# A change to a kernel

A Trainium2 kernel in Tile. Each change is traced through the code before it is run; then its result is given, and at the end why.

## The inputs

From the reference program:

~~~python
D_MODEL = 1024
BATCH = 1
SEQ = 1024
DEPTH = 1
CHUNK = 64
N_BRANCH = 3
BRANCH_WIDTH = D_MODEL // 2
POOL_WINDOWS = (2, 4, 8, 16)
N_POOL_GROUPS = len(POOL_WINDOWS)
POOL_GROUP = BRANCH_WIDTH // N_POOL_GROUPS
CONV_K = 3
SB_HEAD_DIM = 64
SB_HEADS = BRANCH_WIDTH // SB_HEAD_DIM
Q_BLOCK = 128
RMS_EPS = 1e-6
IN_SIZES = (BRANCH_WIDTH,) * 10 + (N_BRANCH * D_MODEL,)
N_IN = sum(IN_SIZES)
kernel_name = "hybrid_pool_conv_stickbreak_block"
_drawn_inputs = setup_inputs
def setup_inputs(seed: int = 0) -> dict:
    key = jax.random.key(seed)
    ks = jax.random.split(key, 10)
    f32 = jnp.float32
    x = jax.random.normal(ks[0], (BATCH, SEQ, D_MODEL), f32)
    pre_norm_g = 1.0 + 0.05 * jax.random.normal(ks[1], (DEPTH, D_MODEL), f32)
    w_in = jax.random.normal(ks[2], (DEPTH, D_MODEL, N_IN), f32) * D_MODEL ** -0.5
    pool_w = jax.random.normal(ks[3], (DEPTH, N_POOL_GROUPS, POOL_GROUP, POOL_GROUP), f32) * POOL_GROUP ** -0.5
    pool_scale = 1.0 + 0.1 * jax.random.normal(ks[4], (DEPTH, BRANCH_WIDTH), f32)
    conv_w = jax.random.normal(ks[5], (DEPTH, CONV_K, BRANCH_WIDTH), f32) * CONV_K ** -0.5
    conv_b = 0.01 * jax.random.normal(ks[6], (DEPTH, BRANCH_WIDTH), f32)
    w_branch = jax.random.normal(ks[7], (DEPTH, N_BRANCH, BRANCH_WIDTH, D_MODEL), f32) * BRANCH_WIDTH ** -0.5
    w_out = jax.random.normal(ks[8], (DEPTH, D_MODEL, D_MODEL), f32) * D_MODEL ** -0.5
    post_norm_g = 1.0 + 0.05 * jax.random.normal(ks[9], (DEPTH, D_MODEL), f32)
    return {"x": x, "pre_norm_g": pre_norm_g, "w_in": w_in, "pool_w": pool_w,
            "pool_scale": pool_scale, "conv_w": conv_w, "conv_b": conv_b,
            "w_branch": w_branch, "w_out": w_out, "post_norm_g": post_norm_g}
def setup_inputs(seed=0):
    import zlib
    import numpy as np
    out = dict(_drawn_inputs(seed))
    spreads = {}
    factors = {'conv_b': 8.0}
    for name, (base, spread) in spreads.items():
        noise = np.random.default_rng([zlib.crc32(name.encode()), seed]).standard_normal(out[name].shape)
        drawn = base * np.exp(spread * noise) if base else spread * noise
        out[name] = __import__('jax').numpy.asarray(drawn.astype(out[name].dtype))
    for name, factor in factors.items():
        out[name] = (out[name] * factor).astype(out[name].dtype)
    return out
~~~

## The kernel

This version passes the check below.

~~~python
from contextlib import ExitStack
import concourse.bass as bass
import concourse.tile as tile
from concourse import mybir
from concourse.masks import make_identity
from concourse._compat import with_exitstack
F32 = mybir.dt.float32
F32R = mybir.dt.float32r
AF = mybir.ActivationFunctionType
ALU = mybir.AluOpType
PSUM = bass.MemoryType.PSUM
P = 128
D = 1024
S = 1024
KB = D // P
HALF = 512
BW = 512
NB = BW // P
EPS = 1e-6
MASKED = -2.0 ** 60
WINDOWS = (2, 4, 8, 16)
PAD = 16
(POOL_V, POOL_G, CONV_X, CONV_GB, CONV_GC, CONV_G, SB_Q, SB_K, SB_V, SB_G, MERGE) = (4 * i for i in range(11))
HALVES = (slice(0, HALF), slice(HALF, S))
TOP, BOT = slice(0, 64), slice(64, P)
def f32(ap):
    return ap.bitcast(F32)
@with_exitstack
def hybrid_block_kernel(ctx, tc, x, g_pre, w_in, pool_w, pool_scale, conv_w, conv_b, w_branch, w_out, g_post, out):
    nc = tc.nc
    op = lambda name, bufs, **kw: ctx.enter_context(tc.tile_pool(name=name, bufs=bufs, **kw))
    const = op("const", 1)
    ps_g = op("ps_g", 3, space=PSUM)
    wraw = op("wraw", 3)
    wsp = op("wsp", 3)
    bigp = op("big", KB)
    def h_tiles(name):
        return [[bigp.tile([P, 4, HALF], F32R, tag="big", name=f"{name}{kh}_{t}") for t in range(2)] for kh in range(2)]
    hh, hl = h_tiles("hh"), h_tiles("hl")
    def block_halves(blocks):
        return [w_in[b, kh] for b in blocks for kh in range(2)]
    order = []
    for blocks in ([SB_K, SB_V], [SB_V + 1, SB_K + 1, SB_Q + 1], [SB_V + 2, SB_K + 2, SB_Q + 2],
                   [SB_G, SB_V + 3, SB_K + 3, SB_Q + 3], [SB_G + 1, SB_G + 2, SB_G + 3]):
        order += block_halves(blocks)
    ready = []
    def split(raw, hi, lo, eng):
        nc.scalar.copy(hi, raw)
        eng.tensor_tensor(out=lo, in0=raw, in1=f32(hi), op=ALU.subtract)
    def weight(raw, eng):
        hi = wsp.tile([P, HALF], F32R, tag="hi", name="w_hi")
        lo = wsp.tile([P, HALF], F32R, tag="lo", name="w_lo")
        split(raw, hi, lo, eng)
        return hi, lo
    def loaded(src, eng):
        raw = wraw.tile([P, HALF], F32, tag="raw", name="w_raw")
        nc.sync.dma_start(raw, src)
        return weight(raw, eng)
    def stationary():
        for n, src in enumerate(order):
            yield loaded(src, nc.vector if n < 4 else nc.gpsimd)
        first = plan[0][1]
        for kh in range(2):
            yield loaded(w_in[first[0], kh], nc.gpsimd)
        for d in range(KB):
            yield loaded(w_branch[2 * KB + d], nc.vector)
        for what, n in plan:
            if what == "branch":
                yield loaded(w_branch[n], nc.gpsimd)
            else:
                yield from pair_parts(n, n is first)
    source = stationary()
    def next_w(ahead=2):
        while len(ready) < 1 + ahead:
            got = next(source, None)
            if got is None:
                break
            ready.append(got)
        return ready.pop(0)
    plan = [("pair", (POOL_G + g, POOL_V + g)) for g in range(NB)]
    for c in range(NB):
        plan += [("pair", (CONV_X + c, CONV_GC + c)), ("pair", (CONV_GB + c, CONV_G + c))]
    for b in (2, 0, 1):
        for d in range(0, KB, 2):
            plan.append(("pair", (MERGE + b * KB + d, MERGE + b * KB + d + 1)))
            if b == 0 or b == 1 and d < 4:
                plan += [("branch", b * KB + d), ("branch", b * KB + d + 1)]
    plan += [("branch", KB + d) for d in range(4, KB)]
    held = {}
    def pair_parts(pair, first):
        a = {}
        for key, n, kh in (("11", pair[0], 0), ("21", pair[1], 0), ("22", pair[1], 1), ("12", pair[0], 1)):
            a[key] = held["raw"].tile([P, HALF], F32, tag="raw", name="s_raw")
            nc.sync.dma_start(a[key], w_in[n, kh])
        def total(a, b, how):
            o = held["sum"].tile([P, HALF], F32, tag="s", name="s")
            nc.vector.tensor_tensor(out=o, in0=a, in1=b, op=how)
            return o
        if not first:
            yield weight(a["11"], nc.gpsimd)
        s1 = total(a["21"], a["22"], ALU.add)
        s2 = total(s1, a["11"], ALU.subtract)
        yield weight(s2, nc.vector if first else nc.gpsimd)
        if not first:
            yield weight(a["12"], nc.gpsimd)
        yield weight(total(a["11"], a["21"], ALU.subtract), nc.gpsimd)
        yield weight(s1, nc.gpsimd)
        yield weight(a["22"], nc.gpsimd)
        yield weight(total(a["12"], s2, ALU.subtract), nc.gpsimd)
    expo = const.tile([P, 4], F32, name="expo")
    nc.gpsimd.memset(expo, -0.5)
    warm = const.tile([P, 1], F32, name="warm")
    nc.scalar.activation(warm, expo[:, 0:1], AF.Sigmoid)
    ident = const.tile([P, P], F32, name="ident")
    make_identity(nc, ident)
    ones = const.tile([P, 1], F32, name="ones")
    nc.gpsimd.memset(ones, 1.0)
    zeros = const.tile([P, 1], mybir.dt.bfloat16, name="zeros")
    ident_r = const.tile([P, P], F32R, name="ident_r")
    mask_r = const.tile([P, P], F32R, name="mask_r")
    pscale_sb = const.tile([P, NB], F32, name="pscale_sb")
    convw_sb = const.tile([P, NB, 3], F32, name="convw_sb")
    convb_sb = const.tile([P, NB], F32, name="convb_sb")
    rcnt = const.tile([P, 4, PAD], F32, name="rcnt")
    cnt = const.tile([P, PAD], F32, name="cnt")
    def load_small():
        nc.vector.memset(zeros, 0.0)
        nc.scalar.copy(ident_r, ident)
        future = wraw.tile([P, HALF], F32, tag="raw", name="future")[:, 0:P]
        nc.vector.memset(future, 0.0)
        nc.gpsimd.affine_select(out=future, in_=future, pattern=[[-1, P]], compare_op=ALU.is_gt, fill=MASKED, base=0,
                                channel_multiplier=1)
        nc.scalar.copy(mask_r, future)
        nc.sync.dma_start(pscale_sb, pool_scale)
        nc.sync.dma_start(convw_sb, conv_w)
        nc.sync.dma_start(convb_sb, conv_b)
        for t in range(PAD):
            nc.gpsimd.memset(cnt[:, t:t + 1], float(t + 1))
        for gi, w in enumerate(WINDOWS):
            nc.vector.tensor_scalar(out=rcnt[:, gi, :], in0=cnt, scalar1=float(w), scalar2=None, op0=ALU.min)
            nc.vector.reciprocal(out=rcnt[:, gi, :], in_=rcnt[:, gi, :])
    def half_block(ps, ws, t):
        n = 0
        for k in range(KB):
            hi, lo = ws[k // 4]
            a = slice(k % 4 * P, (k % 4 + 1) * P)
            for l, r in ((hi, hh), (hi, hl), (lo, hh)):
                nc.tensor.matmul(ps, l[:, a], r[k // 4][t][:, k % 4, :], start=(n == 0), stop=(n == 3 * KB - 1))
                n += 1
            yield k
    def block(post):
        ws = [next_w(), next_w()]
        for t in range(2):
            ps = ps_g.tile([P, HALF], F32, tag="g", name="g_ps")
            for k in half_block(ps, ws, t):
                if k == KB - 1:
                    post(t, ps)
                yield
    def run(gen):
        for _ in gen:
            pass
    def evict(o, ps, t):
        if t == 0:
            nc.scalar.copy(o, ps)
        else:
            nc.vector.tensor_copy(o, ps)
    def copy_into(o):
        return lambda t, ps: evict(o[:, HALVES[t]], ps, t)
    y_sb = []
    ysb_stack = ExitStack()
    ysb_pool = ysb_stack.enter_context(tc.tile_pool(name="ysb", bufs=4))
    qk_stack = ExitStack()
    qkp = qk_stack.enter_context(tc.tile_pool(name="qk", bufs=3))
    def tmp_tile():
        return qkp.tile([P, S], F32, tag="tmp", name="tmp", bufs=2)
    ops = {}
    def part(tag, name, **kw):
        return qkp.tile([P, S], F32R, tag=tag, name=name, **kw)
    def sub(o, a, b):
        nc.vector.tensor_tensor(out=o, in0=a, in1=f32(b), op=ALU.subtract)
    def k_parts(p):
        def post(t, ps):
            ts = HALVES[t]
            if t == 0:
                ops["k", p] = [(part("k", "khi"), part("kl", "klo", bufs=3)) for _ in range(2)]
            for side, other, (hi, lo) in zip((TOP, BOT), (BOT, TOP), ops["k", p]):
                nc.scalar.copy(hi[side, ts], ps[side, :])
                sub(lo[side, ts], ps[side, :], hi[side, ts])
                nc.scalar.copy(hi[other, ts], ps[side, :])
                nc.scalar.copy(lo[other, ts], f32(lo[side, ts]))
        return post
    def q_parts(p):
        def post(t, ps):
            ts = HALVES[t]
            if t == 0:
                ops["q", p] = [part("q", "qa"), part("q", "qb")]
            for side, other, q in zip((TOP, BOT), (BOT, TOP), ops["q", p]):
                nc.scalar.copy(q[side, ts], ps[side, :])
                sub(q[other, ts], ps[side, :], q[side, ts])
        return post
    with tc.tile_pool(name="xp", bufs=1) as xp, tc.tile_pool(name="ps_s", bufs=2, space=PSUM) as ps_s:
        g_bc = xp.tile([P, D], F32, tag="g", name="g_bc")
        nc.scalar.dma_start(g_bc, g_pre.broadcast_to([P, D]))
        xns = []
        def normed(i):
            xt = xp.tile([P, D], F32, tag="xt", name="xt", bufs=8)
            nc.sync.dma_start(xt, x[i * P:(i + 1) * P, :])
            junk = xp.tile([P, D], F32, tag="junk", name="junk")
            ssq = xp.tile([P, 1], F32, tag="ssq", name="ssq", bufs=4)
            nc.scalar.activation(junk, xt, AF.Square, accum_out=ssq)
            var = xp.tile([P, 1], F32, tag="var", name="var", bufs=4)
            nc.vector.tensor_scalar(out=var, in0=ssq, scalar1=1.0 / D, scalar2=EPS, op0=ALU.mult, op1=ALU.add)
            r = xp.tile([P, 1], F32, tag="rstd", name="rstd", bufs=4)
            nc.gpsimd.tensor_tensor(out=r, in0=var, in1=expo[:, 0:1], op=ALU.pow)
            nc.vector.scalar_tensor_tensor(out=xt, in0=xt, scalar=r, in1=g_bc, op0=ALU.mult, op1=ALU.mult)
            xns.append(xt)
        def transposed(i):
            ts = slice(i % 4 * P, (i % 4 + 1) * P)
            for kh in range(2):
                tp = ps_s.tile([P, 4, P], F32, tag="xtp", name="xtp", bufs=4)
                for j in range(4):
                    k = 4 * kh + j
                    nc.tensor.transpose(tp[:, j, :], xns[i][:, k * P:(k + 1) * P], ident)
                hi, lo = hh[kh][i // 4][:, :, ts], hl[kh][i // 4][:, :, ts]
                nc.scalar.copy(hi, tp)
                nc.vector.tensor_tensor(out=lo, in0=tp, in1=f32(hi), op=ALU.subtract)
        for i in range(4):
            normed(i)
        first_w = [next_w(0), next_w(0)]
        for i in range(4):
            transposed(i)
        for i in range(4, 8):
            normed(i)
        q_w = qkp.tile([P, 2, S], F32R, tag="vc", name="q_w", bufs=1)
        second_w = []
        for kh, ks in enumerate(HALVES):
            raw = wraw.tile([P, HALF], F32, tag="raw", name="w_raw")
            nc.sync.dma_start(raw, w_in[SB_Q, kh])
            split(raw, q_w[:, 0, ks], q_w[:, 1, ks], nc.gpsimd)
            second_w.append((q_w[:, 0, ks], q_w[:, 1, ks]))
        blocks = list(zip((first_w, second_w), (k_parts(0), q_parts(0))))
        for t in range(2):
            for ws, post in blocks:
                ps = ps_g.tile([P, HALF], F32, tag="g", name="g_ps")
                run(half_block(ps, ws, t))
                if t == 0 and post is blocks[0][1]:
                    for i in range(4, 8):
                        transposed(i)
                post(t, ps)
    load_small()
    def silu_block(s):
        def post(t, ps):
            nc.scalar.activation(s[:, HALVES[t]], ps, AF.Sigmoid)
            nc.vector.tensor_tensor(out=s[:, HALVES[t]], in0=ps, in1=s[:, HALVES[t]], op=ALU.mult)
        return block(post)
    with tc.tile_pool(name="au", bufs=3) as au, \
            tc.tile_pool(name="wt", bufs=3) as wtp, tc.tile_pool(name="ps_z", bufs=2, space=PSUM) as ps_z, \
            tc.tile_pool(name="ps_w", bufs=2, space=PSUM) as ps_w, \
            tc.tile_pool(name="ps_o", bufs=1, space=PSUM) as ps_o:
        def k_block(p):
            yield from block(k_parts(p))
        def q_block(p):
            yield from block(q_parts(p))
        def v_block(p):
            t = tmp_tile()
            yield from block(copy_into(t))
            ops["vt", p] = t
            if p == 0:
                v_split(0)
        def v_split(p):
            t = ops["vt", p]
            vc = qkp.tile([P, KB, 2, P], F32R, tag="vc", name="vc", bufs=1)
            for b in range(2):
                tp = ps_w.tile([P, 4, 2, 64], F32, tag="tp", name="tp")
                for j in range(4):
                    tok = (4 * b + j) * P
                    nc.tensor.transpose(tp[:, j].rearrange("p a b -> p (a b)"), t[:, tok:tok + P], ident)
                js = slice(4 * b, 4 * b + 4)
                for s in range(2):
                    h_at, l_at = (TOP, BOT) if s == 0 else (BOT, TOP)
                    nc.scalar.copy(vc[:, js, s, h_at], tp[:, :, s, :])
                    sub(vc[:, js, s, l_at], tp[:, :, s, :], vc[:, js, s, h_at])
            ops["v", p] = vc
        def g_block(p):
            s = tmp_tile()
            yield from silu_block(s)
            ops["g", p] = s
            if p < 3:
                nc.gpsimd.tensor_tensor(out=y_sb[p], in0=y_sb[p], in1=s, op=ALU.mult)
        def fillers(p):
            gens = ([v_block(0), v_block(1), k_block(1), q_block(1)], [v_block(2), k_block(2), q_block(2)],
                    [g_block(0), v_block(3), k_block(3), q_block(3)], [g_block(1), g_block(2), g_block(3)])[p]
            for g in gens:
                yield from g
        def logits(p, s, i):
            n = (i + 1) * P
            q = ops["q", p][s]
            k, kl = ops["k", p][s]
            qs = slice(i * P, n)
            sp = au.tile([P, S], F32, tag="sp", name="sp", bufs=4)
            sn = au.tile([P, S], F32, tag="sn", name="sn", bufs=2)
            mid = (i + 1) // 2 * P if n > HALF else 0
            for c0, c1 in ((mid, n), (0, mid)):
                if c0 == c1:
                    continue
                w = c1 - c0
                z = ps_z.tile([P, HALF], F32, tag="z", name="z")
                nc.tensor.matmul(z[:, :w], q[:, qs], k[:, c0:c1], start=True, stop=False)
                if c1 == n:
                    nc.tensor.matmul(z[:, w - P:w], ident_r, mask_r, start=False, stop=False)
                nc.tensor.matmul(z[:, :w], q[:, qs], kl[:, c0:c1], start=False, stop=True)
                nc.scalar.activation(sn[:, c0:c1], z[:, :w], AF.Sigmoid, scale=-0.125)
                nc.scalar.activation(sp[:, c0:c1], z[:, :w], AF.Sigmoid, scale=0.125)
            rev = sn[:, 0:n][:, ::-1]
            nc.vector.tensor_tensor_scan(out=rev, data0=rev, data1=zeros.to_broadcast([P, n]), initial=1.0, op0=ALU.mult,
                                         op1=ALU.max)
            nc.gpsimd.tensor_tensor(out=sp[:, 0:n - 1], in0=sp[:, 0:n - 1], in1=sn[:, 1:n], op=ALU.mult)
            ops["w", p, s, i] = sp
        def transposes(p, s, i):
            sp = ops.pop(("w", p, s, i))
            key = ("wt", p, s, i // 2)
            wh, wl = ops.setdefault(key, ([], []))
            qsub = slice((i % 2) * P, (i % 2) * P + P)
            for c, j0 in enumerate(range(0, i + 1, 4)):
                j1 = min(i + 1, j0 + 4)
                m = j1 - j0
                if c >= len(wh):
                    wh.append(wtp.tile([P, 4, 2 * P], F32R, tag="wh", name="wh"))
                    wl.append(wtp.tile([P, 4, 2 * P], F32R, tag="wl", name="wl"))
                tp = ps_w.tile([P, 4, P], F32, tag="tp", name="tp")
                for j in range(j0, j1):
                    nc.tensor.transpose(tp[:, j - j0, :], sp[:, j * P:(j + 1) * P], ident)
                nc.scalar.copy(wh[c][:, 0:m, qsub], tp[:, 0:m, :])
                sub(wl[c][:, 0:m, qsub], tp[:, 0:m, :], wh[c][:, 0:m, qsub])
        def values(p, s, i):
            wh, wl = ops.pop(("wt", p, s, i // 2))
            vc = ops["v", p]
            rows, other = (BOT, TOP) if s else (TOP, BOT)
            if len(y_sb) <= p:
                y_sb.append(ysb_pool.tile([P, S], F32, tag="ysb", name="ysb"))
            o = ps_o.tile([P, 2 * P], F32, tag="o", name="o")
            for j in range(i + 1):
                cs = slice(0, 2 * P) if j < i else slice(P, 2 * P)
                for wt in (wl, wh):
                    nc.tensor.matmul(o[:, cs], vc[:, j, s, :], wt[j // 4][:, j % 4, cs],
                                     start=(j == 0 and wt is wl), stop=(j == i and wt is wh))
            low = au.tile([P, 2 * P], F32, tag="low", name="low", bufs=2)
            nc.scalar.copy(low[rows, :], o[other, :])
            nc.vector.tensor_tensor(out=y_sb[p][rows, (i - 1) * P:(i + 1) * P], in0=o[rows, :], in1=low[rows, :], op=ALU.add)
        steps = [(p, s, i) for p in range(4) for s in range(2) for i in range(KB)]
        LAG = 3
        AHEAD = 6
        fill = None
        for n in range(len(steps) + LAG + 1):
            if n < len(steps):
                p, s, i = steps[n]
                at = 8 * s + i
                if at == 0:
                    if fill is not None:
                        run(fill)
                    fill = fillers(p)
                    total = (64, 48, 64, 48)[p]
                    used = AHEAD
                    for _ in range(AHEAD):
                        next(fill, None)
                logits(p, s, i)
            else:
                at = 15
            if p == 3:
                done = total * (8 * s + i + 1 + max(0, n - len(steps) + 1)) // (16 + LAG)
            else:
                done = total * (at + 1) // 16
            quota = max(0, done - used)
            used += quota
            for _ in range(quota // 2):
                next(fill, None)
            if 0 <= n - LAG < len(steps):
                transposes(*steps[n - LAG])
            for _ in range(quota - quota // 2):
                next(fill, None)
            m = n - LAG - 1
            if m >= 0 and steps[m][2] % 2 == 1:
                values(*steps[m])
                if steps[m][1:] == (1, KB - 1) and steps[m][0] < 3:
                    v_split(steps[m][0] + 1)
        run(fill)
        for ts in HALVES:
            nc.vector.tensor_tensor(out=y_sb[3][:, ts], in0=y_sb[3][:, ts], in1=ops["g", 3][:, ts], op=ALU.mult)
    qk_stack.close()
    def pool_of(name, bufs, **kw):
        stack = ExitStack()
        return stack.enter_context(tc.tile_pool(name=name, bufs=bufs, reuse_waits="tile", **kw)), stack.close
    dram = op("dram", 1, space=bass.MemoryType.DRAM)
    def kept(name, n):
        return [dram.tile([P, S], F32, tag=f"{name}{i}", name=f"{name}{i}") for i in range(n)]
    proj_d, gp_d, gc_d, yp_d, yc_d = kept("proj", KB), kept("gp", KB), kept("gc", KB), kept("yp", NB), kept("yc", NB)
    def split_y(y, pool):
        hi = pool.tile([P, S], F32R, tag="yhi", name="yhi")
        lo = pool.tile([P, S], F32R, tag="ylo", name="ylo")
        split(y, hi, lo, nc.vector)
        return hi, lo
    def branch_proj(ys, weights, post, banks):
        whi, wlo = weights
        for t in range(2):
            pp = banks.tile([P, HALF], F32, tag="pp", name="pp")
            n = 0
            for k in range(NB):
                a = slice(k * P, (k + 1) * P)
                yh, yl = ys[k]
                for l, r in ((wlo, yh), (whi, yl), (whi, yh)):
                    nc.tensor.matmul(pp, l[:, a], r[:, HALVES[t]], start=(n == 0), stop=(n == 3 * NB - 1))
                    n += 1
            post(HALVES[t], pp)
    ps_p = op("ps_p", 3, space=PSUM)
    tpool, close_t = pool_of("quarters", 6, side="right")
    (b11, b12), (b21, b22) = [[(hh[kh][t], hl[kh][t]) for t in range(2)] for kh in range(2)]
    def quarter(name):
        return tuple(tpool.tile([P, 4, HALF], F32R, tag="t", name=f"{name}{x}") for x in "hl")
    t1, t2, t3 = quarter("t1"), quarter("t2"), quarter("t3")
    t4 = b12
    stp, close_stp = pool_of("stp", 2, side="right")
    ysp, close_ysp = pool_of("ysp", 4, side="right")
    def build_quarters(j):
        def temp():
            return stp.tile([P, HALF], F32, tag="q", name="q", bufs=6)
        def whole(b):
            o = temp()
            nc.vector.tensor_tensor(out=o, in0=f32(b[0][:, j, :]), in1=f32(b[1][:, j, :]), op=ALU.add)
            return o
        def minus(a, b, q):
            o = temp()
            nc.vector.tensor_tensor(out=o, in0=a, in1=b, op=ALU.subtract)
            split(o, q[0][:, j, :], q[1][:, j, :], nc.vector)
            return o
        f12, f22 = whole(b12), whole(b22)
        d1 = minus(f12, whole(b11), t1)
        d2 = minus(f22, d1, t2)
        minus(f22, f12, t3)
        minus(whole(b21), d2, t4)
    def product(b):
        hi, lo = next_w()
        at_g = turn[0] % 5 < 3
        bank = ps_g.tile([P, HALF], F32, tag="g", name="g_ps") if at_g else held["q"].tile([P, HALF], F32, tag="q", name="q_ps")
        turn[0] += 1
        n = 0
        for j in range(4):
            a = slice(j * P, (j + 1) * P)
            for l, r in ((hi, b[0]), (hi, b[1]), (lo, b[0])):
                nc.tensor.matmul(bank, l[:, a], r[:, j, :], start=(n == 0), stop=(n == 11))
                n += 1
        return bank
    turn = [0]
    early = []
    early += [product(b11), product(b21)]
    y_parts = [split_y(y, ysp) for y in y_sb]
    ysb_stack.close()
    held["raw"] = op("sraw", 5, reuse_waits="tile")
    held["sum"] = op("ssum", 3, reuse_waits="tile")
    for d in range(KB):
        o = stp.tile([P, S], F32, tag="o", name="proj")
        branch_proj(y_parts, next_w(), lambda ts, pp: nc.scalar.copy(o[:, ts], pp), ps_p)
        nc.sync.dma_start(proj_d[d], o)
        if d % 2 == 0:
            build_quarters(d // 2)
    close_ysp()
    close_stp()
    tmps, close_tmps = pool_of("tmps", 1, side="right")
    held["q"] = op("ps_q", 2, space=PSUM, reuse_waits="tile")
    def run_pair(fin0, fin1, mid=None):
        m1, u2, u3 = [tmps.tile([P, HALF], F32, tag=t, name=t) for t in ("m1", "u2", "u3")]
        p1, p2 = early or (product(b11), None)
        nc.scalar.copy(m1, p1)
        if p2 is not None:
            fin0(0, p2, m1)
            early.clear()
        added(u2, product(t2), m1)
        if p2 is None:
            fin0(0, product(b21), m1)
        added(u3, product(t3), u2)
        m5 = product(t1)
        added(u2, m5, u2)
        fin1(1, m5, u3)
        fin1(0, product(t4), u3)
        if mid is not None:
            mid()
        fin0(1, product(b22), u2)
    def added(o, ps, add):
        nc.vector.tensor_tensor(out=o, in0=ps, in1=add, op=ALU.add)
    def copy_fin(o):
        return lambda t, ps, add: added(o[:, HALVES[t]], ps, add)
    def gate_fin(g):
        def fin(t, ps, add):
            o = g[:, HALVES[t]]
            added(o, ps, add)
            nc.scalar.activation(o, o, AF.Sigmoid)
        return fin
    def summed(ps, add):
        u = gpool.tile([P, HALF], F32, tag="pr", name="u", bufs=2)
        added(u, ps, add)
        return u
    def silu_fin(s):
        def fin(t, ps, add):
            u = summed(ps, add)
            nc.scalar.activation(s[:, HALVES[t]], u, AF.Sigmoid)
            nc.vector.tensor_tensor(out=s[:, HALVES[t]], in0=u, in1=s[:, HALVES[t]], op=ALU.mult)
        return fin
    def times_fin(o):
        def fin(t, ps, add):
            u = summed(ps, add)
            nc.vector.tensor_tensor(out=o[:, HALVES[t]], in0=u, in1=o[:, HALVES[t]], op=ALU.mult)
        return fin
    def padded(pool, tag, bufs=1):
        return pool.tile([P, PAD + S], F32, tag=tag, name=tag, bufs=bufs)
    def conv_branch(pool, mid):
        for c in range(NB):
            xc = padded(pool, "pb2")[:, PAD:]
            z = padded(pool, "pb0")
            nc.vector.memset(z[:, 0:PAD], 0.0)
            run_pair(copy_fin(xc), copy_fin(z[:, PAD:]), mid if c == 0 else None)
            nc.vector.tensor_tensor(out=z[:, PAD:], in0=z[:, PAD:], in1=xc, op=ALU.mult)
            acc = padded(pool, "pb1")[:, PAD:]
            nc.vector.tensor_scalar(out=acc, in0=z[:, PAD - 2:PAD - 2 + S], scalar1=convw_sb[:, c, 0:1],
                                    scalar2=convb_sb[:, c:c + 1], op0=ALU.mult, op1=ALU.add)
            for j in (1, 2):
                nc.vector.scalar_tensor_tensor(out=acc, in0=z[:, PAD - 2 + j:PAD - 2 + j + S], scalar=convw_sb[:, c, j:j + 1],
                                               in1=acc, op0=ALU.mult, op1=ALU.add)
            s = gpool.tile([P, S], F32, tag="g", name="sig")
            run_pair(times_fin(acc), silu_fin(s))
            nc.vector.tensor_tensor(out=s, in0=acc, in1=s, op=ALU.mult)
            nc.sync.dma_start(yc_d[c], s)
    def pool_branch(pool):
        raw = wraw.tile([P, HALF], F32, tag="raw", name="pw")
        pw_hi = pool.tile([P, HALF], F32R, tag="pwh", name="pwh", bufs=1)
        pw_lo = pool.tile([P, HALF], F32R, tag="pwl", name="pwl", bufs=1)
        nc.sync.dma_start(raw, pool_w)
        split(raw, pw_hi, pw_lo, nc.vector)
        def mix(gi, s, ph, pl):
            a = slice(gi * P, (gi + 1) * P)
            for t in range(2):
                mx = ps_p.tile([P, HALF], F32, tag="pp", name="mx")
                for n, (l, r) in enumerate(((pw_lo, ph), (pw_hi, pl), (pw_hi, ph))):
                    nc.tensor.matmul(mx, l[:, a], r[:, HALVES[t]], start=(n == 0), stop=(n == 2))
                nc.vector.scalar_tensor_tensor(out=s[:, HALVES[t]], in0=mx, scalar=pscale_sb[:, gi:gi + 1],
                                               in1=s[:, HALVES[t]], op0=ALU.mult, op1=ALU.mult)
            nc.sync.dma_start(yp_d[gi], s)
        last = None
        for gi, w in enumerate(WINDOWS):
            v, nxt, spare = padded(pool, "v", 2), padded(pool, "pb1"), padded(pool, "pb2")
            cur = v
            for b_ in (v, nxt, spare):
                nc.vector.memset(b_[:, 0:PAD], 0.0)
            s = gpool.tile([P, S], F32, tag="g", name="sig")
            run_pair(silu_fin(s), copy_fin(v[:, PAD:]), last)
            sh = 1
            while sh < w:
                nc.vector.tensor_tensor(out=nxt[:, PAD:], in0=cur[:, PAD:], in1=cur[:, PAD - sh:PAD + S - sh], op=ALU.add)
                cur, nxt, spare = nxt, spare, nxt
                sh *= 2
            hd = pool.tile([P, PAD], F32, tag="phd", name="phd", bufs=1)
            nc.vector.tensor_tensor(out=hd, in0=cur[:, PAD:2 * PAD], in1=rcnt[:, gi, :], op=ALU.mult)
            nc.vector.scalar_tensor_tensor(out=nxt[:, PAD:], in0=cur[:, PAD:], scalar=1.0 / w, in1=v[:, PAD:],
                                           op0=ALU.mult, op1=ALU.subtract)
            nc.vector.tensor_tensor(out=nxt[:, PAD:2 * PAD], in0=hd, in1=v[:, PAD:2 * PAD], op=ALU.subtract)
            ph = gpool.tile([P, S], F32R, tag="g", name="ph")
            pl = gpool.tile([P, S], F32R, tag="g", name="pl")
            split(nxt[:, PAD:], ph, pl, nc.vector)
            last = lambda gi=gi, s=s, ph=ph, pl=pl: mix(gi, s, ph, pl)
        return last
    gpool = op("gates", 4, reuse_waits="tile")
    def gate_pair():
        gs = [gpool.tile([P, S], F32, tag="g", name="g") for _ in range(2)]
        run_pair(gate_fin(gs[0]), gate_fin(gs[1]))
        return gs
    def part_of(src, ts):
        o = gpool.tile([P, HALF], F32, tag="pr", name="pr", bufs=2)
        nc.sync.dma_start(o, src[:, ts])
        return o
    def parts_in_dram(d):
        return [part_of(proj_d[d], ts) for ts in HALVES]
    work, close_work = pool_of("work", 2)
    conv_branch(work, pool_branch(work))
    close_work()
    for d in range(0, KB, 2):
        prs = parts_in_dram(d)
        for i, g in enumerate(gate_pair()):
            for ts, pr in zip(HALVES, prs if i == 0 else parts_in_dram(d + 1)):
                nc.vector.tensor_tensor(out=g[:, ts], in0=g[:, ts], in1=pr, op=ALU.mult)
            nc.sync.dma_start(proj_d[d + i], g)
    ypp, close_ypp = pool_of("ypp", 4)
    def y_parts_of(srcs):
        parts = []
        for src in srcs:
            hi = ypp.tile([P, S], F32R, tag="yhi", name="yhi")
            lo = ypp.tile([P, S], F32R, tag="ylo", name="ylo")
            for ts in HALVES:
                split(part_of(src, ts), hi[:, ts], lo[:, ts], nc.vector)
            parts.append((hi, lo))
        return parts
    def merged(ys, d, g, prs, take):
        def post(ts, pp):
            nc.vector.tensor_tensor(out=g[:, ts], in0=pp, in1=g[:, ts], op=ALU.mult)
            nc.gpsimd.tensor_tensor(out=g[:, ts], in0=prs[0 if ts is HALVES[0] else 1], in1=g[:, ts], op=ALU.add)
            if take is not None:
                take(d, ts, g[:, ts])
        branch_proj(ys, next_w(), post, ps_p)
        if take is None:
            nc.sync.dma_start(proj_d[d], g)
    def gated(ys, pairs=KB // 2):
        for d in range(0, 2 * pairs, 2):
            prs = parts_in_dram(d)
            for i, g in enumerate(gate_pair()):
                merged(ys, d + i, g, prs if i == 0 else parts_in_dram(d + 1), None)
    m_parts = {}
    def take_merged(d, ts, m):
        if d not in m_parts:
            o = (held["m"].tile([P, 2, S], F32R, tag="m", name="m", bufs=4) if d < 4
                 else bigp.tile([P, 2, S], F32R, tag="big", name="m"))
            m_parts[d] = (o[:, 0, :], o[:, 1, :])
        split(m, m_parts[d][0][:, ts], m_parts[d][1][:, ts], nc.vector)
    def out_weight(o, d, es):
        raw = wraw.tile([P, HALF], F32, tag="raw", name="wo_raw")
        nc.sync.dma_start(raw, w_out[d, :, es])
        split(raw, o[:, 0, :], o[:, 1, :], nc.gpsimd)
        return o[:, 0, :], o[:, 1, :]
    wo = ([], [])
    def taken_back():
        for d in range(KB):
            if d < 4:
                m = held["m"].tile([P, S], F32, tag="mr", name="mr", bufs=2)
                nc.sync.dma_start(m, proj_d[d])
                take_merged(d, slice(0, S), m)
            if d % 2 == 0:
                o = bigp.tile([P, 4, HALF], F32R, tag="big", name="oh")
            wo[0].append(out_weight(o[:, d % 2 * 2:d % 2 * 2 + 2, :], d, HALVES[0]))
            yield d
    coming_back = taken_back()
    waiting = []
    def take(*merged_half):
        waiting.append(merged_half)
        if len(waiting) > 1:
            take_merged(*waiting.pop(0))
        next(coming_back, None)
    gated(y_parts_of(yp_d))
    y_conv = y_parts_of(yc_d)
    gated(y_conv, 2)
    gs = gate_pair() + gate_pair()
    close_tmps()
    close_t()
    held["m"] = op("fin", 1, side="right", reuse_waits="tile")
    next(coming_back)
    for d in range(4, KB):
        merged(y_conv, d, gs[d - 4], parts_in_dram(d), take)
    take_merged(*waiting.pop(0))
    for _ in coming_back:
        pass
    close_ypp()
    wo1p = op("wo1", KB, reuse_waits="tile")
    fin = held["m"]
    gpost_sb = fin.tile([P, D], F32, tag="gpost", name="gpost_sb")
    nc.sync.dma_start(gpost_sb, g_post.broadcast_to([P, D]))
    for d in range(KB):
        wo[1].append(out_weight(wo1p.tile([P, 2, HALF], F32R, tag="wo", name="wo"), d, HALVES[1]))
    def out_products(i, ps, ds, h, es):
        a = slice(i * P, (i + 1) * P)
        for d in ds:
            (mh, ml), (oh, ol) = m_parts[d], wo[h][d]
            for n, (l, r) in enumerate(((ml, oh), (mh, ol), (mh, oh))):
                nc.tensor.matmul(ps, l[:, a], r[:, es], start=(d == 0 and n == 0), stop=(d == KB - 1 and n == 2))
    turn = [0]
    def out_bank():
        turn[0] += 1
        return (ps_g.tile([P, HALF], F32, tag="g", name="o_ps") if turn[0] % 2
                else ps_p.tile([P, HALF], F32, tag="pp", name="o_ps"))
    def square(ps, var):
        junk = fin.tile([P, HALF], F32, tag="junk", name="junk")
        ssq = fin.tile([P, 1], F32, tag="ssq", name="ssq", bufs=4)
        nc.scalar.activation(junk[:, 0:ps.shape[-1]], ps, AF.Square, accum_out=ssq)
        o = fin.tile([P, 1], F32, tag="var", name="var", bufs=S // P + 4)
        if var is None:
            nc.vector.tensor_scalar(out=o, in0=ssq, scalar1=1.0 / D, scalar2=EPS, op0=ALU.mult, op1=ALU.add)
        else:
            nc.vector.scalar_tensor_tensor(out=o, in0=ssq, scalar=1.0 / D, in1=var, op0=ALU.mult, op1=ALU.add)
        return o
    def scaled(ps, o, es):
        nc.vector.tensor_tensor(out=o, in0=ps, in1=gpost_sb[:, es], op=ALU.mult)
    kept_o, kept_var = [], []
    def first_half(i, ps):
        kept_var.append(square(ps, None))
        o = (held["raw"].tile([P, HALF], F32, tag="raw", name="o0") if i < 5
             else held["sum"].tile([P, HALF], F32, tag="s", name="o0"))
        scaled(ps, o, HALVES[0])
        kept_o.append(o)
    n_tok = S // P
    ahead = [ps_g.tile([P, HALF], F32, tag="g", name="o_ps") for _ in range(3)]
    for ds in (range(KB - 1), range(KB - 1, KB)):
        for i in range(3):
            out_products(i, ahead[i], ds, 0, slice(0, HALF))
    for i in range(n_tok):
        if i < 3:
            ps = ahead[i]
        else:
            ps = out_bank()
            out_products(i, ps, range(KB), 0, slice(0, HALF))
        first_half(i, ps)
    for i in range(n_tok):
        a = slice(i * P, (i + 1) * P)
        xr = gpool.tile([P, D], F32, tag="g", name="xr")
        nc.sync.dma_start(xr, x[a, :])
        o1 = gpool.tile([P, HALF], F32, tag="pr", name="o1", bufs=2)
        var = kept_var[i]
        pieces = (slice(0, HALF),) if i < n_tok - 1 else (slice(0, 256), slice(256, HALF))
        for es in pieces:
            ps = out_bank()[:, 0:es.stop - es.start]
            out_products(i, ps, range(KB), 1, es)
            var = square(ps, var)
            scaled(ps, o1[:, es], slice(HALF + es.start, HALF + es.stop))
        r = fin.tile([P, 1], F32, tag="rstd", name="rstd", bufs=2)
        nc.gpsimd.tensor_tensor(out=r, in0=var, in1=expo[:, 0:1], op=ALU.pow)
        for o, es in [(kept_o[i], HALVES[0])] + [(o1[:, es], slice(HALF + es.start, HALF + es.stop)) for es in pieces]:
            nc.vector.scalar_tensor_tensor(out=o, in0=o, scalar=r, in1=xr[:, es], op0=ALU.mult, op1=ALU.add)
            nc.sync.dma_start(out[a, es], o)
_INS = ["x", "pre_norm_g", "w_in", "pool_w", "pool_scale", "conv_w", "conv_b", "w_branch", "w_out", "post_norm_g"]
_OUTS = [((S, D), "float32")]
def kernel(**inputs):
    import numpy as _np
    import concourse.bacc as _bacc
    import concourse.tile as _tile
    from concourse import mybir as _mybir
    from concourse.bass_utils import run_bass_kernel_spmd as _run
    x = _np.asarray(inputs["x"]).reshape(S, D)
    v = {"x": x}
    v.update((name, _np.asarray(inputs[name])) for name in _INS[1:])
    rows = lambda a, n: a.reshape(n, P).T
    v["pre_norm_g"] = v["pre_norm_g"].reshape(1, D)
    nb = v["w_in"].shape[-1] // P
    v["w_in"] = v["w_in"].reshape(2, 4, P, nb, P).transpose(3, 0, 2, 1, 4).reshape(nb, 2, P, HALF)
    v["pool_w"] = v["pool_w"].reshape(NB, P, P).transpose(1, 0, 2).reshape(P, HALF)
    v["pool_scale"] = rows(v["pool_scale"], NB)
    v["conv_w"] = v["conv_w"].reshape(3, NB, P).transpose(2, 1, 0)
    v["conv_b"] = rows(v["conv_b"], NB)
    v["w_branch"] = v["w_branch"].reshape(3, NB, P, KB, P).transpose(0, 3, 2, 1, 4).reshape(3 * KB, P, HALF)
    v["w_out"] = v["w_out"].reshape(KB, P, D)
    v["post_norm_g"] = v["post_norm_g"].reshape(1, D)
    nc = _bacc.Bacc("TRN2", target_bir_lowering=False, num_devices=1)
    arrays, args = {}, []
    for name in v:
        a = _np.ascontiguousarray(v[name])
        arrays[f"in_{name}_dram"] = a
        args.append(nc.dram_tensor(f"in_{name}_dram", a.shape, _mybir.dt.from_np(a.dtype), kind="ExternalInput").ap())
    for i, (shape, dtype) in enumerate(_OUTS):
        dt = _mybir.dt.from_np(_np.dtype(dtype))
        args.append(nc.dram_tensor(f"out_{i}_dram", shape, dt, kind="ExternalOutput").ap())
    with _tile.TileContext(nc) as tc:
        hybrid_block_kernel(tc, *args)
    r = _run(nc, [arrays], core_ids=[0])
    return _np.asarray(r.results[0]["out_0_dram"]).reshape(1, S, D)
~~~

## The check

Each version is built for the chip and then run in the instruction-level simulator with its race detector on. The run must end, and the outputs must be finite and agree with the reference within bounds. A version can fail by a data race, a semaphore race, a deadlock, NaN or inf, wrong values, a read of memory that it has not written, or a refusal by the build. The simulator fills memory that was never written with NaN and refuses most reads of bytes that still belong to an earlier tile. Tile gives a tile its slot at its first write; tiles of one tag take their slots in the order in which the code first writes them, while other ready work may be reordered; a deadlock over slots is found when the kernel is built.

## Change 1, to the kernel above

~~~diff
--- before.py
+++ after.py
@@ -58,7 +58,7 @@
         return weight(raw, eng)
     def stationary():
         for n, src in enumerate(order):
-            yield loaded(src, nc.vector if n < 4 else nc.gpsimd)
+            yield loaded(src, nc.vector if 2 <= n < 4 else nc.gpsimd)
         first = plan[0][1]
         for kh in range(2):
             yield loaded(w_in[first[0], kh], nc.gpsimd)
@@ -139,13 +139,13 @@
         for gi, w in enumerate(WINDOWS):
             nc.vector.tensor_scalar(out=rcnt[:, gi, :], in0=cnt, scalar1=float(w), scalar2=None, op0=ALU.min)
             nc.vector.reciprocal(out=rcnt[:, gi, :], in_=rcnt[:, gi, :])
-    def half_block(ps, ws, t):
+    def half_block(ps, ws, t, cols=slice(0, HALF)):
         n = 0
         for k in range(KB):
             hi, lo = ws[k // 4]
             a = slice(k % 4 * P, (k % 4 + 1) * P)
             for l, r in ((hi, hh), (hi, hl), (lo, hh)):
-                nc.tensor.matmul(ps, l[:, a], r[k // 4][t][:, k % 4, :], start=(n == 0), stop=(n == 3 * KB - 1))
+                nc.tensor.matmul(ps[:, cols], l[:, a], r[k // 4][t][:, k % 4, cols], start=(n == 0), stop=(n == 3 * KB - 1))
                 n += 1
             yield k
     def block(post):
@@ -200,11 +200,13 @@
         return post
     with tc.tile_pool(name="xp", bufs=1) as xp, tc.tile_pool(name="ps_s", bufs=2, space=PSUM) as ps_s:
         g_bc = xp.tile([P, D], F32, tag="g", name="g_bc")
-        nc.scalar.dma_start(g_bc, g_pre.broadcast_to([P, D]))
         xns = []
-        def normed(i):
+        def load(i):
             xt = xp.tile([P, D], F32, tag="xt", name="xt", bufs=8)
             nc.sync.dma_start(xt, x[i * P:(i + 1) * P, :])
+            xns.append(xt)
+        def normed(i):
+            xt = xns[i]
             junk = xp.tile([P, D], F32, tag="junk", name="junk")
             ssq = xp.tile([P, 1], F32, tag="ssq", name="ssq", bufs=4)
             nc.scalar.activation(junk, xt, AF.Square, accum_out=ssq)
@@ -213,7 +215,6 @@
             r = xp.tile([P, 1], F32, tag="rstd", name="rstd", bufs=4)
             nc.gpsimd.tensor_tensor(out=r, in0=var, in1=expo[:, 0:1], op=ALU.pow)
             nc.vector.scalar_tensor_tensor(out=xt, in0=xt, scalar=r, in1=g_bc, op0=ALU.mult, op1=ALU.mult)
-            xns.append(xt)
         def transposed(i):
             ts = slice(i % 4 * P, (i % 4 + 1) * P)
             for kh in range(2):
@@ -224,29 +225,44 @@
                 hi, lo = hh[kh][i // 4][:, :, ts], hl[kh][i // 4][:, :, ts]
                 nc.scalar.copy(hi, tp)
                 nc.vector.tensor_tensor(out=lo, in0=tp, in1=f32(hi), op=ALU.subtract)
-        for i in range(4):
+        def q_weights():
+            for kh, ks in enumerate(HALVES):
+                raw = wraw.tile([P, HALF], F32, tag="raw", name="w_raw")
+                nc.sync.dma_start(raw, w_in[SB_Q, kh])
+                split(raw, q_w[:, 0, ks], q_w[:, 1, ks], nc.gpsimd)
+                yield q_w[:, 0, ks], q_w[:, 1, ks]
+        load(0)
+        load(1)
+        nc.sync.dma_start(g_bc, g_pre.broadcast_to([P, D]))
+        normed(0)
+        normed(1)
+        first_w = [next_w(0), next_w(0)]
+        load(2)
+        load(3)
+        transposed(0)
+        normed(2)
+        q_w = qkp.tile([P, 2, S], F32R, tag="vc", name="q_w", bufs=1)
+        second_w = list(q_weights())
+        transposed(1)
+        normed(3)
+        k_post, q_post = k_parts(0), q_parts(0)
+        k_ps, q_ps = [ps_g.tile([P, HALF], F32, tag="g", name="g_ps") for _ in range(2)]
+        run(half_block(k_ps, first_w, 0, slice(0, 256)))
+        transposed(2)
+        run(half_block(q_ps, second_w, 0, slice(0, 256)))
+        transposed(3)
+        for i in range(4, 8):
+            load(i)
             normed(i)
-        first_w = [next_w(0), next_w(0)]
-        for i in range(4):
-            transposed(i)
-        for i in range(4, 8):
-            normed(i)
-        q_w = qkp.tile([P, 2, S], F32R, tag="vc", name="q_w", bufs=1)
-        second_w = []
-        for kh, ks in enumerate(HALVES):
-            raw = wraw.tile([P, HALF], F32, tag="raw", name="w_raw")
-            nc.sync.dma_start(raw, w_in[SB_Q, kh])
-            split(raw, q_w[:, 0, ks], q_w[:, 1, ks], nc.gpsimd)
-            second_w.append((q_w[:, 0, ks], q_w[:, 1, ks]))
-        blocks = list(zip((first_w, second_w), (k_parts(0), q_parts(0))))
-        for t in range(2):
-            for ws, post in blocks:
-                ps = ps_g.tile([P, HALF], F32, tag="g", name="g_ps")
-                run(half_block(ps, ws, t))
-                if t == 0 and post is blocks[0][1]:
-                    for i in range(4, 8):
-                        transposed(i)
-                post(t, ps)
+        for i, (ps, ws, post) in enumerate(((k_ps, first_w, k_post), (q_ps, second_w, q_post))):
+            for n in half_block(ps, ws, 0, slice(256, HALF)):
+                if i == 1 and n % 2 == 1:
+                    transposed(4 + n // 2)
+            post(0, ps)
+        for ws, post in ((first_w, k_post), (second_w, q_post)):
+            ps = ps_g.tile([P, HALF], F32, tag="g", name="g_ps")
+            run(half_block(ps, ws, 1))
+            post(1, ps)
     load_small()
     def silu_block(s):
         def post(t, ps):
~~~

### Trace

1. The hunks in order:
 - `stationary`: the `lo` subtract of weight tiles n=0,1 moves from VectorE to GpSimd; tags `raw`, `hi`, `lo`.
 - `half_block`: gains `cols`, slicing the `ps` output and the moving operand.
 - `g_bc`: its DMA moves from the scalar queue to sync, after `load(0)` and `load(1)`.
 - `load` is split out of `normed`, and `xns.append` moves into it.
 - `q_weights` becomes a generator; `q_w` keeps tag `vc`.
 - The schedule for tokens 0-3 is interleaved, and `k_ps` and `q_ps` (tag `g`, 3 slots) are filled in two column halves.
 - `transposed(4..7)` moves inside the second q half.
 - The t=1 blocks run at the end, with the same two post closures.

2. GpSimd subtract. `eng.tensor_tensor(out=lo, in0=raw, in1=f32(hi), ...)` has `raw`, `hi` and `lo` all in SBUF. The Trainium skill's PSUM page bars GpSimd only from PSUM. For n=0 and 1 the condition `2 <= n < 4` is false, giving gpsimd; n=2,3 give vector; n=4 onward gives gpsimd. The subtraction itself is unchanged and is the one that GpSimd already runs from n=4 onward, so the operands are legal.

3. Names and order of x. Does `normed(i)` read the right tile?
 - `load(0)`, `load(1)` fill `xns[0]`, `xns[1]` before `normed(0)`, `normed(1)`.
 - `load(2)`, `load(3)` precede `normed(2)`, `normed(3)`.
 - In the loop 4..7, `load(i)` comes immediately before `normed(i)`.
 - List index equals i throughout, and tag `xt` has 8 slots for 8 tiles.
 `g_bc` is written by the sync DMA before the first `scalar_tensor_tensor` that reads it. Tile generates that wait from the tile access. The DMA has no cast, so sync is legal for it.

4. Is each transposed tile normalised first? The sequence is normed 0, normed 1, transposed 0, normed 2, transposed 1, normed 3, k half, transposed 2, q half, transposed 3, normed 4..7. Each index i has its `normed` before its `transposed`. `ident` was made earlier.

5. Which columns exist when the first halves run? `half_block(k_ps, first_w, 0, slice(0, 256))` reads `hh[kh][0][:, k%4, 0:256]` and the same part of `hl`.
 - `transposed(0)` writes columns 0:128 for all four j and both kh; `transposed(1)` writes 128:256.
 - Both are issued before, so k=0, k=4 and k=7 all find written bytes.
 - The q first half reads the same columns.
 - `transposed(2)` writes 256:384, disjoint from those reads.
 - The second halves read 256:512, complete after `transposed(3)`.

6. PSUM accumulation in halves. Does the second start spoil the first half?
 - First group on `k_ps[:, 0:256]`: 24 matmuls, start at n=0, stop at n=23.
 - Second group on `k_ps[:, 256:512]`: again start at n=0, which clears written bits over the whole 2 KiB bank. The Trainium skill's PSUM page says only bits are cleared, and unwritten bytes keep readable data.
 - No matmul returns to columns 0:256, so no accumulate is turned into an overwrite. The fault would require two groups open at once, but the first group has had all 24 products.
 - Within the second group the first matmul writes all 256 columns and sets their bits, and the other 23 add.
 The `q_ps` groups lie in another bank and are also closed before the restart. The page states that matmuls complete in program order, so the finished half is not overtaken.

7. Transposes inside the second q group. With i==1 the generator yields n=0..7. The calls are n=1 → 4, n=3 → 5, n=5 → 6, n=7 → 7. No index is skipped or repeated. Each transpose writes an `xtp` bank, separate from `q_ps`, so its start clears only its own bank. The last call, at n=7, precedes every t=1 `half_block`, so `hh[kh][1]` and `hl[kh][1]` are full, columns 0:512.

8. Banks and slots.
 - `ps_g` has 3 banks and `xtp` 4, each tile 512 fp32 = one bank: 7 of 8, unchanged.
 - `k_ps` takes slot 0 and `q_ps` slot 1 by first write. The t=1 k bank takes slot 2. The t=1 q bank waits for `k_ps`, whose last reader is `post(0, k_ps)`, issued earlier.
 - `xtp` sees 16 tiles over 4 slots, each freed by a scalar copy and a vector subtract that depend on nothing later.
 - No cycle appears in these.

9. Could the weight slots deadlock? `next_w(0)` loads exactly one tile each time, so `first_w` holds two of three `hi`/`lo` slots.
 - Tag `raw`: n=0 takes slot 0, n=1 slot 1, q half 0 slot 2, q half 1 waits for raw 0.
 - Raw 0 is released by a scalar copy and a GpSimd subtract, whose queue neighbours are the pow of tokens 0 and 1. Those need x tiles and `g_bc`-independent statistics, all loaded ahead on sync.
 - x loads 4..7 are written behind the waiting q load, but nothing that releases raw 0 needs them. The chain only points backwards.
 - `q_w`: 2048 fp32 in the single `vc` slot, as `vc` has 8*2*128 = 2048. Its last reader is the t=1 q block; `v_split(0)` writes `vc` later.

10. Big tiles: tag `big` has 8 slots for `hh` and `hl`, eight tiles in all, so no reuse happens here. The first writes follow the former order, since t=0 tiles are touched before t=1 tiles.

11. Post closures. `k_post` and `q_post` are made once each. `post(0, ps)` creates `ops["k", 0]` and `ops["q", 0]` and reads all 512 columns, after both halves. `post(1, ps)` fills the second token half of the same tiles. The former order was k0, q0, k1, q1, and it stays so.

12. Other users of `half_block`. `block` calls it without `cols`, giving `ps[:, 0:512]` and a full moving operand. Width 256 in F32R also occurs in `values`, whose `cs` spans 256. Each output remains inside one bank.

13. Weighing. Steps 2 to 12 leave no open fault. The riskiest new access is the read of `k_ps[:, 0:256]` after the bank's second start. It is closed by the bits-only clearing and by `half_block` finishing its first column group before the second begins. The forecast is a pass.

Verdict before the run: it passes the check (chance of passing: 93 in 100).

### Result

The version passed the check. It also gave the right result on a Trainium2 chip.

## Why change 1 passed

A near version read memory that it had not written, or went out of bounds:

~~~text
RuntimeError: Attempt to read data for sbuf tensor g_bc_109 (id: 26) accessed memory that's uninitialized
~~~

From that version to this one:

~~~diff
--- before.py
+++ after.py
@@ -202,9 +202,10 @@
         g_bc = xp.tile([P, D], F32, tag="g", name="g_bc")
         xns = []
-        def normed(i):
+        def load(i):
             xt = xp.tile([P, D], F32, tag="xt", name="xt", bufs=8)
             nc.sync.dma_start(xt, x[i * P:(i + 1) * P, :])
-            if i == 1:
-                nc.sync.dma_start(g_bc, g_pre.broadcast_to([P, D]))
+            xns.append(xt)
+        def normed(i):
+            xt = xns[i]
             junk = xp.tile([P, D], F32, tag="junk", name="junk")
             ssq = xp.tile([P, 1], F32, tag="ssq", name="ssq", bufs=4)
@@ -215,5 +216,4 @@
             nc.gpsimd.tensor_tensor(out=r, in0=var, in1=expo[:, 0:1], op=ALU.pow)
             nc.vector.scalar_tensor_tensor(out=xt, in0=xt, scalar=r, in1=g_bc, op0=ALU.mult, op1=ALU.mult)
-            xns.append(xt)
         def transposed(i):
             ts = slice(i % 4 * P, (i % 4 + 1) * P)
@@ -232,7 +232,12 @@
                 split(raw, q_w[:, 0, ks], q_w[:, 1, ks], nc.gpsimd)
                 yield q_w[:, 0, ks], q_w[:, 1, ks]
+        load(0)
+        load(1)
+        nc.sync.dma_start(g_bc, g_pre.broadcast_to([P, D]))
         normed(0)
         normed(1)
         first_w = [next_w(0), next_w(0)]
+        load(2)
+        load(3)
         transposed(0)
         normed(2)
@@ -248,4 +253,5 @@
         transposed(3)
         for i in range(4, 8):
+            load(i)
             normed(i)
         for i, (ps, ws, post) in enumerate(((k_ps, first_w, k_post), (q_ps, second_w, q_post))):
~~~

Every `normed(i)` reads `g_bc` in its `scalar_tensor_tensor`, so the gain must be written before `normed(0)` in program order. Tile, by its own description, draws dependencies from the accesses it has traced. A read traced before any write has no producer to wait for.

The passing code issues `load(0)`, `load(1)`, then `nc.sync.dma_start(g_bc, ...)`, and only then `normed(0)`. The near version put that DMA inside `normed` under `if i == 1:`, so `normed(0)` used `g_bc` before any write. The message names exactly that tensor: "sbuf tensor g_bc_109 ... uninitialized". It does not name the reading instruction; the multiply of token 0 is the likely one. Splitting out `load` lets two x tiles go ahead of the gain on the sync queue without putting the gain behind its first reader.

The second risk is the column split. The Trainium skill's PSUM page says a start clears the bank's written bits, not its data. `run(half_block(k_ps, first_w, 0, slice(0, 256)))` completes its 24 matmuls before the group on `slice(256, HALF)` starts in that bank, and the same holds for `q_ps`. The columns are disjoint and nothing accumulates into the first half again. The simulator pass and the separate chip run both agree.

The trace in hindsight. The forecast was right. Step 3 closed the place where the near version broke: it puts the `g_bc` DMA before the first `scalar_tensor_tensor` that reads it. Step 13 nevertheless ranked the second start in `k_ps` as the riskiest access; step 6 closes that one soundly. The recount gives 24 matmuls per group, 7 PSUM banks, 16 `xtp` tiles and 2048 elements in `q_w`, as written. The result settles the open doubts on slot deadlock in step 9 and on reading a bank filled by two groups in step 6. No step rested on left-out lines.

To carry over. When a load is moved behind others or into a helper to reorder a DMA queue, check that it is still issued before the first call that reads its tile, trip 0 included. When one PSUM bank is filled in column halves, check that the first group is complete before the second start.
